# A change to a kernel

A Trainium2 kernel in raw Bass for eight cores. Each change is traced through the code before it is run; then its result is given, and at the end why.

## The inputs

From the reference program:

~~~python
D_MODEL = 1024
BATCH = 2
SEQ = 16384
DEPTH = 2
DEC_BATCH = 8
DEC_SEQ = 16
PAST_LEN = 1024
CHUNK = 64
WINDOW = 128
N_WIN_CHUNKS = WINDOW // CHUNK
HEAD_DIM = 64
N_Q_HEADS = 8
N_KV_HEADS = 2
GROUP = N_Q_HEADS // N_KV_HEADS
ATTN_WIDTH = N_Q_HEADS * HEAD_DIM
KV_WIDTH = N_KV_HEADS * HEAD_DIM
POOL_WINDOWS = (2, 4, 8, 16)
N_POOL_GROUPS = 4
POOL_WIDTH = 512
POOL_GROUP_DIM = POOL_WIDTH // N_POOL_GROUPS
POOL_MAXW = max(POOL_WINDOWS)
POOL_HIST = POOL_MAXW - 1
N_BRANCHES = 2
IN_WIDTH = ATTN_WIDTH + 2 * KV_WIDTH + POOL_WIDTH + N_BRANCHES * D_MODEL
D_FF = 2816
CONV_WIDTH = 3
CONV_HIST = CONV_WIDTH - 1
EPS = 1e-6
NEG_INF = -1e30
kernel_name = "hybrid_streaming_swa_pool_convffn_step"
def setup_inputs(seed: int = 0) -> dict:
    key = jax.random.key(seed)
    ks = jax.random.split(key, 24)
    def nrm(k, shape, scale):
        return jax.random.normal(k, shape, jnp.float32) * scale
    return {
        'x_prompt': nrm(ks[0], (BATCH, SEQ, D_MODEL), 1.0),
        'x_sample': nrm(ks[1], (DEC_BATCH, DEC_SEQ, D_MODEL), 1.0),
        'cache_k': nrm(ks[2], (DEPTH, DEC_BATCH, WINDOW, N_KV_HEADS, HEAD_DIM), 1.0),
        'cache_v': nrm(ks[3], (DEPTH, DEC_BATCH, WINDOW, N_KV_HEADS, HEAD_DIM), 1.0),
        'state_pool': nrm(ks[4], (DEPTH, DEC_BATCH, POOL_HIST, POOL_WIDTH), 1.0),
        'state_conv': nrm(ks[5], (DEPTH, DEC_BATCH, CONV_HIST, 2 * D_FF), 1.0),
        'norm_mix': 1.0 + nrm(ks[6], (DEPTH, D_MODEL), 0.05),
        'w_in': nrm(ks[7], (DEPTH, D_MODEL, IN_WIDTH), D_MODEL ** -0.5),
        'q_norm': 1.0 + nrm(ks[8], (DEPTH, HEAD_DIM), 0.05),
        'k_norm': 1.0 + nrm(ks[9], (DEPTH, HEAD_DIM), 0.05),
        'sinks': nrm(ks[10], (DEPTH, N_Q_HEADS), 1.0),
        'w_pool': nrm(ks[11], (DEPTH, N_POOL_GROUPS, POOL_GROUP_DIM, POOL_GROUP_DIM), POOL_GROUP_DIM ** -0.5),
        'pool_scale': 1.0 + nrm(ks[12], (DEPTH, POOL_WIDTH), 0.05),
        'w_br_attn': nrm(ks[13], (DEPTH, ATTN_WIDTH, D_MODEL), ATTN_WIDTH ** -0.5),
        'w_br_pool': nrm(ks[14], (DEPTH, POOL_WIDTH, D_MODEL), POOL_WIDTH ** -0.5),
        'gate_bias': nrm(ks[15], (DEPTH, N_BRANCHES, D_MODEL), 0.01),
        'w_out': nrm(ks[16], (DEPTH, D_MODEL, D_MODEL), D_MODEL ** -0.5),
        'norm_ffn': 1.0 + nrm(ks[17], (DEPTH, D_MODEL), 0.05),
        'w_up': nrm(ks[18], (DEPTH, D_MODEL, 2 * D_FF), D_MODEL ** -0.5),
        'conv_w': nrm(ks[19], (DEPTH, CONV_WIDTH, 2 * D_FF), CONV_WIDTH ** -0.5),
        'conv_b': nrm(ks[20], (DEPTH, 2 * D_FF), 0.01),
        'w_down': nrm(ks[21], (DEPTH, D_FF, D_MODEL), D_FF ** -0.5),
    }
~~~

## The kernel

This version passes the check below. Parts that the changes do not touch are left out, as marked.

~~~python
from contextlib import ExitStack
import numpy as np
import concourse.bass as bass
import concourse.mybir as mybir
from concourse.bass_utils import run_bass_kernel_spmd
F32 = mybir.dt.float32
BF16 = mybir.dt.bfloat16
ACTF = mybir.ActivationFunctionType
ALU = mybir.AluOpType
NCORES = 8
D = 1024
OWN_TILES = 32
# ... lines 13 to 16 left out
NSLOT = 6
UEL = 4096
# ... lines 19 to 22 left out
NGV = 4
NPTB = 3
NSQ = 3
XNW = 530
PW = 528
WINS = (2, 4, 8, 16)
HB = (66, 2)
OFF_G = {"n1": 0, "nk": 0, "n2": 8}
OFF_GB = [16, 24]
OFF_PS = 32
OFF_CW = [36, 80, 124]
OFF_CB, OFF_GQ, OFF_GK, OFF_SK = 168, 212, 213, 214
UNITS = (["kv", "pin", "q", "ya"] + [f"g{i}" for i in range(4)] + ["out0", "out1"] + [f"up{f}" for f in range(11)]
         + [f"dn{m}" for m in range(8)] + ["wb"])
# ... lines 37 to 43 stand in the diff
        self.step = step
        self.n = 0
        self.count = {}
    def tick(self, *key):
        self.n += self.step
        self.count[key] = self.n
        return self.sem
    def at(self, *key):
        return self.count.get(key, 0)
    def restart(self):
        self.n = 0
class Banks:
    def __init__(self, nc, es):
        self.full = [es.enter_context(nc.semaphore(f"full{b}")) for b in range(8)]
        self.free = [es.enter_context(nc.semaphore(f"free{b}")) for b in range(8)]
# ... lines 59 to 69 left out
    def of(self, *job):
        return self.place.get(job, (0, 0))
# ... lines 72 to 75 left out
    def wait_ge(self, sem, value):
        if value > self.seen.get(sem.num, 0):
            self.seen[sem.num] = value
            self.e.wait_ge(sem, value)
class Count:
    def wait_ge(self, *a, **k):
        return self
# ... lines 83 to 85 left out
    items = []
# ... lines 87 to 99 left out
        for gi, tiles in enumerate(takes):
# ... lines 101 to 114 left out
def build_nc():
    nc = bass.Bass("TRN2", target_bir_lowering=False)
    def din(name, shape, dt=F32):
        return nc.dram_tensor(name, list(shape), dt, kind="ExternalInput").ap()
    def dout(name, shape, dt=F32):
        return nc.dram_tensor(name, list(shape), dt, kind="ExternalOutput").ap()
    xT = din("xT", [D, NTOK + TS])
    wun = din("wun", [2 * NU, 128, UEL])
# ... lines 123 to 142 left out
    vs_o = dout("vs", [2, 128, 128])
    ps_o = dout("pso", [2, 128, 64])
# ... lines 145 to 150 stand in the diff
            return es.enter_context(nc.sbuf_tensor(name, list(shape), dt))
        x = [sb(f"x{i}", [128, 8, 512], F32) for i in range(2)]
        xn = [sb(f"xn{i}", [128, 8, XNW], BF16) for i in range(2)]
        mixT = sb("mixT", [128, 8, 512], BF16)
        mixF = mixT[:].rearrange("p k t -> p (k t)").bitcast(F32)
# ... lines 156 to 158 left out
        wslot = [sb(f"wslot{i}", [128, UEL], BF16) for i in range(NSLOT)]
        ybf = sb("ybf", [128, 4, 1024], BF16)
# ... lines 161 to 169 left out
        dT = sb("dT", [128, 4, 512], BF16)
        dF = dT[:].rearrange("p g t -> p (g t)").bitcast(F32)
        aT = sb("aT", [128, 4, 512], BF16)
        ksq = aT[:].rearrange("p h t -> p (h t)").rearrange("p (k c) -> p k c", k=8)
# ... lines 174 to 179 stand in the diff
        S4 = gvF[:, 2112:2112 + 3 * PW].rearrange("p (g t) -> p g t", g=3)
# ... lines 181 to 186 stand in the diff
        srt = [sb(f"srt{i}", [128, 512], F32) for i in range(2)]
        rstdk = srt[0][:, 0:256]
# ... lines 189 to 191 left out
        ctmp = acc[:, 0:NCH]
# ... lines 193 to 207 left out
        psb = [es.enter_context(nc.psum_tensor(f"psb{i}", [128, 512], F32)) for i in range(8)]
        def ev(name, step=1):
            return Ev(nc, es, name, step)
        P = Banks(nc, es)
        x_in = [[ev(f"x_in{b}{m}", 16) for m in range(8)] for b in range(2)]
        xs_in = ev("xs_in", 16)
        xk_in = ev("xk_in", 16)
        x_out = [[ev(f"x_out{b}{m}", 16) for m in range(8)] for b in range(2)]
        xs_out = ev("xs_out", 16)
        w_in = [ev(f"w_in{s}", 16) for s in range(NSLOT)]
        w_cast = [ev(f"w_cast{s}", 16) for s in range(NSLOT)]
        w_back = [ev(f"w_back{s}", 16) for s in range(NSLOT)]
        w_dram = [ev(f"w_dram{s}", 16) for s in range(4)]
        wp_in = ev("wp_in", 16)
        c_bones, c_cache = ev("c_bones", 16), ev("c_cache", 16)
        c_pv, c_hv, c_bias, c_hist = ev("c_pv", 16), ev("c_hv", 16), ev("c_bias", 16), ev("c_hist", 16)
# ... lines 224 to 229 stand in the diff
        headsq, headrs, part_v = ev("headsq"), ev("headrs"), ev("part_v")
        state_a = ev("state_a")
        carried, laid = ev("carried"), ev("laid")
        biased, recip = ev("biased"), ev("recip")
        pooled_s, pooled = ev("pooled_s"), ev("pooled")
        gated, mixed = ev("gated"), ev("mixed")
        conv_a, conv_v, histed, edged, gelud, acted, acted_v, edge_c = (
            ev("conv_a"), ev("conv_v"), ev("histed"), ev("edged"), ev("gelud"), ev("acted"), ev("acted_v"), ev("edge_c"))
# ... lines 238 to 244 stand in the diff
        items = make_items()
        NI = len(items)
        def pvc(l, off, n=1):
# ... lines 248 to 253 stand in the diff
        for u in ("q", "pin", "kv", "wb"):
# ... lines 255 to 262 stand in the diff
            d_ = [(it, f"up{f}") for f in range(11)] + [(it, f"dn{m}") for m in range(8)]
            STREAM += a_s + c_s + wb_ + d_
            RELEASE += a_r + c_r + wb_ + d_
# ... lines 266 to 276 left out
        def unit(w, it, u):
            s = SLOT[(it, u)]
            if from_input((it, u)):
                w.wait_ge(w_cast[s].sem, w_cast[s].at(it, u))
            else:
                w.wait_ge(w_in[s].sem, w_in[s].at(it, u))
            return wslot[s]
        def final_job(it, u):
# ... lines 285 to 289 left out
                return it, "q3"
            if u == "ya":
# ... lines 292 to 297 stand in the diff
                return it, "out", 4 * int(u[3]) + 3
            if u[:2] == "up":
                return it, "up", 2 * int(u[2:]) + 1, 1
            return it, "down", int(u[2:])
        def heads_of(g):
            return (["kk"] if g["lead"] else []) + ["k", "q0", "q1", "q2", "q3"]
# ... lines 304 to 352 left out
        def pe(e):
            w = Waits(e)
            def begin(*job):
                b, before = P.take(*job)
                w.wait_ge(P.free[b], before)
                return b
            def taken(*job):
                b, u = P.of(*job)
                w.wait_ge(P.free[b], u)
# ... lines 362 to 371 left out
                    w.wait_ge(squared.sem, squared.at(it, "n1", m))
# ... lines 373 to 405 left out
                        w.wait_ge(normed.sem, normed.at(it, "n1", k))
# ... lines 407 to 413 left out
                    w.wait_ge(normed.sem, normed.at(it, "n1", k))
                    ins = e.matmul(out=psb[b][0:n, c:c + 128], lhsT=xn[g["b"]][:, k, t["col"]:t["col"] + n], rhs=wv[:, k, 128:256],
                                   start=(k == 0), stop=(k == 7))
                if t is g["tiles"][-1]:
# ... lines 418 to 432 left out
                    w.wait_ge(normed.sem, normed.at(it, "n1", k))
# ... lines 434 to 456 left out
                it, tl = g["it"], g["tiles"]
# ... lines 458 to 487 left out
                if ti >= len(g["tiles"]):
                    return
                it, t = g["it"], g["tiles"][ti]
# ... lines 491 to 506 left out
                if ti >= len(g["tiles"]):
                    return
                it, t = g["it"], g["tiles"][ti]
# ... lines 510 to 524 left out
                if ti >= len(g["tiles"]):
                    return
                it, t = g["it"], g["tiles"][ti]
# ... lines 528 to 555 left out
            def down_first(g, n):
# ... lines 557 to 560 left out
                b1 = begin(g["it"], "down", 1)
# ... lines 562 to 578 left out
            def down_attend(g, n):
# ... lines 580 to 597 left out
                outs(n, 2)
                dens(n, 3)
# ... lines 600 to 607 stand in the diff
                        o = (m % 2) * 128 + (256 if br == 0 else 0)
                        b = begin(it, "g", br, m)
                        for k in range(8):
                            ins = e.matmul(out=psb[b][:, 0:N], lhsT=wg[:, k, o:o + 128], rhs=xb[:, k, 0:N], start=(k == 0), stop=(k == 7))
                        ins.then_inc(P.full[b], 1)
                        b = begin(it, "y", br, m)
                        if br:
                            w.wait_ge(pooled.sem, pooled.at(it))
# ... lines 616 to 618 left out
                            for k in range(4):
                                ins = e.matmul(out=psb[b][:, 0:N], lhsT=ybf[:, k, m * 128:m * 128 + 128], rhs=dT[:, k, 0:N], start=(k == 0), stop=(k == 3))
                        else:
                            for t in g["tiles"]:
                                taken(it, "ao", t["ti"])
                            wy = unit(w, it, "ya")[:].rearrange("p (k c) -> p k c", k=4)
                            for k in range(4):
                                ins = e.matmul(out=psb[b][:, 0:N], lhsT=wy[:, k, m * 128:m * 128 + 128], rhs=aT[:, k, 0:N], start=(k == 0), stop=(k == 3))
                        ins.then_inc(P.full[b], 1)
            def out_part(g, m, b, k0, k1):
                it, N = g["it"], g["N"]
                wo = unit(w, it, f"out{m // 4}")[:].rearrange("p (k c) -> p k c", k=8)
# ... lines 631 to 636 stand in the diff
            def out_proj(g, n):
                it = g["it"]
                bs = []
                for m in range(2):
                    bs.append(begin(it, "out", m))
# ... lines 642 to 652 left out
            def up(g):
                it, N, xb = g["it"], g["N"], xn[g["b"]]
                for j in range(22):
                    wu = unit(w, it, f"up{j // 2}")[:].rearrange("p (k c) -> p k c", k=8)
                    for half in range(2):
                        o = half * 256 + (j % 2) * 128
                        b = begin(it, "up", j, half)
                        for k in range(8):
                            w.wait_ge(normed.sem, normed.at(it, "n2", k))
                            ins = e.matmul(out=psb[b][:, 0:N], lhsT=wu[:, k, o:o + 128], rhs=xb[:, k, 0:N], start=(k == 0), stop=(k == 7))
# ... lines 663 to 680 left out
        def act(e):
            w = Waits(e)
            def preload(func):
                e.activation(out=dmy[:], in_=epst[:], func=func)
            def square(it, ni, m):
                g = items[it]
                N = g["N"]
                w.wait_ge(x_in[g["b"]][m].sem, x_in[g["b"]][m].at(it))
                if g["lead"]:
                    w.wait_ge(xs_in.sem, xs_in.at(it))
                if ni == "n2":
                    b, u = P.of(it, "out", m)
                    w.wait_ge(P.free[b], u)
                n = SQN[(it, ni, m)]
                if n >= NSQ:
                    pi, pn, pm = SQAT[n - NSQ]
                    w.wait_ge(summed.sem, summed.at(pi, pn, max(pm, 1)))
                e.activation(out=sqb[n % NSQ][:, 0:N], in_=x[g["b"]][:, m, 0:N], func=ACTF.Square).then_inc(squared.tick(it, ni, m), 1)
# ... lines 699 to 747 left out
                it, l, tl = g["it"], g["l"], g["tiles"]
# ... lines 749 to 770 left out
                for t in g["tiles"]:
# ... lines 772 to 794 left out
                it, tl = g["it"], g["tiles"]
# ... lines 796 to 821 left out
            def probs(g, ti):
                if ti >= len(g["tiles"]):
                    return
                it, t = g["it"], g["tiles"][ti]
                for si, s in enumerate(parts_of(t)):
                    n = s["n"]
                    oo = slice(s["o"], s["o"] + n)
                    for X in range(2):
                        nk = 128 if X == 0 else s["nk"]
                        for h in range(2):
                            b, u = P.of(it, "sc", ti, si, X, h)
# ... lines 833 to 838 stand in the diff
                if ti >= len(g["tiles"]):
                    return
                it, n = g["it"], g["tiles"][ti]["n"]
# ... lines 842 to 844 left out
                e.activation(out=rv, in_=rv, func=ACTF.Ln).then_inc(recip.tick(it, ti, "ln"), 1)
                w.wait_ge(recip.sem, recip.at(it, ti, "ln"))
                e.activation(out=rv, in_=rv, func=ACTF.Exp, scale=-1.0).then_inc(recip.tick(it, ti, "ex"), 1)
# ... lines 848 to 857 left out
            def attend(g):
# ... lines 859 to 861 left out
                probs(g, 2)
                recips(g, 1)
# ... lines 864 to 871 stand in the diff
                    w.wait_ge(pooled.sem, pooled.at(it))
                    w.wait_ge(mixed.sem, mixed.at(it, m - NGV))
                    for br in (1, 0):
                        b, u = P.of(it, "g", br, m)
                        w.wait_ge(P.full[b], u)
                        e.activation(out=gv[:, 2 * ub + br, 0:N], in_=psb[b][:, 0:N], func=ACTF.Sigmoid,
                                     bias=pvc(l, OFF_GB[br] + m, 1), scale=1.0).then_inc(P.free[b], 1)
# ... lines 879 to 894 left out
            def convolve(g):
                it, l, N = g["it"], g["l"], g["N"]
                def gelu(j):
                    ub = (it * 22 + j) % NGV
                    w.wait_ge(edged.sem, edged.at(it, j))
                    e.activation(out=gv[:, 2 * ub, 0:N], in_=gv[:, 2 * ub, 0:N], func=ACTF.Gelu).then_inc(gelud.tick(it, j), 1)
                for j in range(22):
                    n = it * 22 + j
                    ub = n % NGV
                    if j >= NGV:
                        w.wait_ge(acted.sem, acted.at(it, j - NGV))
                    for half in range(2):
# ... lines 907 to 909 left out
                        e.activation(out=gv[:, 2 * ub + half, 0:N], in_=psb[b][:, 0:N], func=ACTF.Identity, bias=pvc(l, OFF_CB + c, 1),
                                     scale=pvc(l, OFF_CW[2] + c, 1)).then_inc(conv_a.tick(it, c), 1)
# ... lines 912 to 939 left out
        def dve(e):
# ... lines 941 to 986 left out
                    for t in g["tiles"]:
# ... lines 988 to 1011 left out
                w.wait_ge(pooled.sem, pooled.at(g["it"] - 1))
                e.tensor_copy(out=pinT[:, :, 32:48], in_=psb[b][:, 0:64].rearrange("p (c t) -> p c t", c=4)).then_inc(P.free[b], 1)
            def pool_means(g):
# ... lines 1015 to 1019 left out
                for q in range(4):
                    b, u = P.of(it, "pin", q)
                    w.wait_ge(P.free[b], u)
                    for (a, z, d) in pin_pieces(g):
# ... lines 1024 to 1032 left out
                        for (c0, c1) in cuts:
                            s = slice(d + c0 - a, d + c1 - a)
                            ins = e.scalar_tensor_tensor(out=dT[:, q, c0:c1], in0=PSUMS[q][:, s], scalar=1.0 / WINS[q], in1=pinT[:, q, s],
                                                         op0=ALU.mult, op1=ALU.subtract)
                            ins.then_inc(pooled.tick(it) if q == 3 and c1 == N else pooled.tick(it, q, c0), 1)
            def bias(g, ti):
                if ti >= len(g["tiles"]):
                    return
                it, t = g["it"], g["tiles"][ti]
# ... lines 1042 to 1052 left out
            def den(g, ti):
                if ti >= len(g["tiles"]):
                    return
                it, n, l = g["it"], g["tiles"][ti]["n"], g["l"]
# ... lines 1057 to 1059 left out
                e.tensor_tensor(out=rden[ti][:, 0:4 * n].rearrange("p (h q) -> p h q", h=4),
                                in0=psb[b][:].rearrange("p (h q) -> p h q", h=4)[:, :, 0:n],
                                in1=esink[:, l * 4:l * 4 + 4].unsqueeze(2).to_broadcast([128, 4, n]), op=ALU.add).then_inc(P.free[b], 1)
            def attended(g, ti):
                if ti >= len(g["tiles"]):
                    return
                it, t = g["it"], g["tiles"][ti]
                n = t["n"]
                b, u = P.of(it, "ao", ti)
                w.wait_ge(P.full[b], u)
# ... lines 1070 to 1077 stand in the diff
                        b, u = P.of(it, "g", br, m)
                        w.wait_ge(P.free[b], u)
                        b, u = P.of(it, "y", br, m)
                        w.wait_ge(P.full[b], u)
                        v = gv[:, 2 * ub + br, 0:N]
                        e.tensor_tensor(out=v, in0=psb[b][:, 0:N], in1=v, op=ALU.mult).then_inc(P.free[b], 1)
# ... lines 1084 to 1086 left out
                    e.tensor_tensor(out=mixT[:, m, 0:N], in0=gv[:, 2 * ub, 0:N], in1=gv[:, 2 * ub + 1, 0:N], op=ALU.add).then_inc(mixed.tick(it, m), 1)
            def out_add(g, m):
                it, N, xb = g["it"], g["N"], g["b"]
                b, u = P.of(it, "out", m)
                w.wait_ge(P.full[b], u)
                w.wait_ge(normed.sem, normed.at(it, "n1", m))
# ... lines 1093 to 1150 left out
            def convolve(g):
# ... lines 1152 to 1165 left out
                for j in (20, 21):
                    ub = (it * 22 + j) % NGV
                    w.wait_ge(gelud.sem, gelud.at(it, j))
                    e.tensor_tensor(out=actT[:, j, 0:N], in0=gv[:, 2 * ub, 0:N], in1=gv[:, 2 * ub + 1, 0:N], op=ALU.mult).then_inc(acted_v.tick(it, j), 1)
            def down_add(g, m):
                it, N, xb = g["it"], g["N"], g["b"]
# ... lines 1172 to 1183 left out
                else:
                    v = x[xb][:, m, 0:N]
                    e.tensor_tensor(out=v, in0=psb[b][:, 0:N], in1=v, op=ALU.add).then_inc(P.free[b], 1)
            def down_attended(g, n):
# ... lines 1188 to 1197 left out
                bias(n, 3)
                down_add(g, 4)
                attended(n, 1)
                den(n, 2)
# ... lines 1202 to 1207 stand in the diff
                down_add(g, 7)
            w.wait_ge(c_hv.sem, c_hv.at(0))
            e.tensor_copy(out=hv64[:], in_=hvt[:, 0:1].to_broadcast([128, 64])).then_inc(c_hv64.tick(0), 1)
# ... lines 1211 to 1235 left out
        def cast_load(e, w, i):
            if i < NS and from_input(STREAM[i]):
# ... lines 1238 to 1240 left out
                e.dma_start(out=wslot[s][:, 0:n], in_=wun[items[it]["l"] * NU + UIDX[u], :, 0:n]).then_inc(w_cast[s].tick(it, u), 16)
        def plain_load(e, w, i):
            if i < NS and not from_input(STREAM[i]):
# ... lines 1244 to 1249 stand in the diff
                else:
                    for p in range(4):
                        w.wait_ge(w_dram[p].sem, w_dram[p].at(u))
                e.dma_start(out=wslot[s][:, 0:n], in_=wsc[l * NU + UIDX[u], :, 0:n]).then_inc(w_in[s].tick(it, u), 16)
        def write_back(e, w, it, u):
            if written_back((it, u)):
                s, n = SLOT[(it, u)], usize(u)
                w.wait_ge(w_cast[s].sem, w_cast[s].at(it, u))
                e.dma_start(out=wsc[UIDX[u], :, 0:n], in_=wslot[s][:, 0:n]).then_inc(w_back[s].tick(it, u), 16)
        CASTS = [(u, p) for u in UNITS if u != "wb" for p in range(4)]
        RPOS = {un: i for i, un in enumerate(RELEASE)}
        def pool(e):
# ... lines 1262 to 1274 left out
            def after(it, u):
                cast_load(e, w, RPOS[(it, u)] + NSLOT)
            def add_square(it, ni, m):
# ... lines 1278 to 1283 left out
                if m == 1:
                    e.tensor_tensor(out=acc[:, 0:N], in0=sqb[(n - 1) % NSQ][:, 0:N], in1=sq, op=ALU.add).then_inc(summed.tick(it, ni, m), 1)
                    return
                w.wait_ge(summed.sem, summed.at(it, ni, m - 1))
                if m == 7:
                    i = NORMS.index((it, ni))
                    if i > 0:
# ... lines 1291 to 1296 stand in the diff
                e.tensor_copy(out=pinT[:, :, 0:16], in_=pinhist[l][:]).then_inc(laid.tick(it), 1)
            def pool_sums(g, prev):
                it, W = g["it"], pin_width(g)
                if prev:
                    w.wait_ge(acted_v.sem, acted_v.at(prev["it"], 21))
                    w.wait_ge(acted.sem, acted.at(prev["it"], 19))
# ... lines 1303 to 1311 left out
                e.tensor_tensor(out=S2[:, :, 1:W], in0=pinT[:, :, 1:W], in1=pinT[:, :, 0:W - 1], op=ALU.add).then_inc(pooled_s.tick(it, 2), 1)
# ... lines 1313 to 1317 left out
                e.tensor_tensor(out=S4[:, 2, 15:W], in0=S2[:, 3, 15:W], in1=S2[:, 3, 7:W - 8], op=ALU.add).then_inc(pooled_s.tick(it), 1)
            def carry(g):
                if g["final"]:
                    return
                it, t, W = g["it"], g["tiles"][-1], pin_width(g)
# ... lines 1323 to 1331 left out
                b, u = P.of(it, "v")
                w.wait_ge(P.free[b], u)
# ... lines 1334 to 1339 stand in the diff
                cw0, cw1 = pvc(l, OFF_CW[0], NCH), pvc(l, OFF_CW[1], NCH)
# ... lines 1341 to 1346 stand in the diff
                    w.wait_ge(histed.sem, histed.at(it - 1, 43, "p"))
                e.tensor_tensor(out=corr[:, :, 0], in0=hs[:, :, 0], in1=cw0, op=ALU.mult).then_inc(edge_c.tick(it, 0), 1)
                e.tensor_tensor(out=ctmp[:, :], in0=hs[:, :, 1], in1=cw1, op=ALU.mult).then_inc(edge_c.tick(it, 1), 1)
                w.wait_ge(edge_c.sem, edge_c.at(it, 1))
                e.tensor_tensor(out=corr[:, :, 0], in0=corr[:, :, 0], in1=ctmp[:, :], op=ALU.add).then_inc(edge_c.tick(it, 2), 1)
                e.tensor_tensor(out=corr[:, :, 1], in0=hs[:, :, 1], in1=cw0, op=ALU.mult).then_inc(edge_c.tick(it), 1)
            def convolve(g):
                it, N = g["it"], g["N"]
                cv = corr[:].rearrange("p (h j) t -> p h j t", h=2)
                def product(j):
                    ub = (it * 22 + j) % NGV
                    w.wait_ge(gelud.sem, gelud.at(it, j))
                    e.tensor_tensor(out=actT[:, j, 0:N], in0=gv[:, 2 * ub, 0:N], in1=gv[:, 2 * ub + 1, 0:N], op=ALU.mult).then_inc(acted.tick(it, j), 1)
                w.wait_ge(edge_c.sem, edge_c.at(it))
                for j in range(22):
                    ub = (it * 22 + j) % NGV
                    for half in range(2):
                        b, u = P.of(it, "up", j, half)
                        w.wait_ge(P.free[b], u)
                    v = gv[:, 2 * ub:2 * ub + 2, 0:2]
# ... lines 1367 to 1372 stand in the diff
                        after(it, f"up{f}")
            e.memset(epst[:], EPS).then_inc(c_mem.tick("eps"), 1)
            e.memset(ones[:], 1.0 / D).then_inc(c_mem.tick("ones"), 1)
            cast_load(e, w, 0)
            e.dma_start(out=bones[:], in_=bones_d).then_inc(c_bones.tick(0), 16)
# ... lines 1378 to 1382 left out
            for l in range(2):
                e.dma_start(out=kcache[l][:], in_=ckT_d[l]).then_inc(c_cache.tick(1), 16)
                e.dma_start(out=Vcache[l][:], in_=cv_d[l]).then_inc(c_cache.tick(2), 16)
                e.dma_start(out=pinhist[l][:], in_=sph_d[l].rearrange("p (c t) -> p c t", c=4)).then_inc(c_cache.tick(0), 16)
# ... lines 1387 to 1392 left out
            for u in ("kv", "wb"):
                after(0, u)
            carry(items[0])
            for g in items:
# ... lines 1397 to 1411 stand in the diff
                for m in range(4, 8):
                    add_square(it, "n2", m)
                after(it, "out1")
# ... lines 1415 to 1432 left out
        def sp(e):
# ... lines 1434 to 1436 left out
            def after(it, u):
                r = RPOS[(it, u)]
                if r + 2 < NS:
                    write_back(e, w, *RELEASE[r + 2])
                plain_load(e, w, r + NSLOT)
# ... lines 1442 to 1460 left out
                b, u = P.of(it - 1, "ao", len(items[it - 1]["tiles"]) - 1)
# ... lines 1462 to 1491 left out
            def states_out(g):
                it, l = g["it"], g["l"]
                for t in g["tiles"]:
                    if is_state(t):
                        h = "s" if t["kind"] == "m" else "p"
                        w.wait_ge(state_a.sem, state_a.at(it, "pin", 3))
                        e.dma_start(out=(ps_o if h == "s" else po_o)[l], in_=p32[:].rearrange("p c t -> p (c t)")).then_inc(st_p.tick(l, h), 16)
                        w.wait_ge(state_a.sem, state_a.at(it, "v", h))
                        if h == "s":
                            e.dma_start(out=vs_o[l, 128 - TS:128, :], in_=v32[0:TS, :]).then_inc(st_v.tick(l, h), 16)
                        else:
                            e.dma_start(out=vo_o[l], in_=v32[:, :]).then_inc(st_v.tick(l, h), 16)
                        b, u = P.of(it, "k")
                        w.wait_ge(P.free[b], u)
                        e.dma_start(out=(kTs_o if h == "s" else kTo_o)[l], in_=kn32[:, 0:TS if h == "s" else 128]).then_inc(st_k.tick(l, h), 16)
            def conv_out(g):
                it, l = g["it"], g["l"]
                for t in g["tiles"]:
                    if is_state(t):
# ... lines 1511 to 1516 stand in the diff
            for m in range(8):
                load(items[0], m)
            pool_matrix(items[0])
            e.dma_start(out=cfix[:], in_=cfix_d).then_inc(c_fix.tick(0), 16)
            for X, src in enumerate((biasA_d, biasB_d)):
                e.dma_start(out=actF[:, X * 1024:(X + 1) * 1024], in_=src.rearrange("p h q -> p (h q)")).then_inc(c_bias.tick(X), 16)
            for l in range(2):
                e.dma_start(out=hist[("s", l)][:], in_=scT_d[l]).then_inc(c_hist.tick(l), 16)
            for un in RELEASE[0:2]:
                write_back(e, w, *un)
            for u in ("q", "pin", "kv", "wb"):
                after(0, u)
            states_out(items[0])
            for m in range(8):
                load(items[1], m)
            for g in items:
# ... lines 1533 to 1540 stand in the diff
                after(it, "out1")
                if n:
                    for u in ("q", "pin", "kv"):
                        after(n["it"], u)
                    if n["lead"]:
                        after(n["it"], "wb")
                    states_out(n)
                if it == 2:
# ... lines 1549 to 1556 stand in the diff
                    store(g, m)
                    after(it, f"dn{m}")
                    if far and m > 1 and not g["lead"]:
                        load(far, m - 2)
                if g["lead"]:
                    store_samples(g)
                    w.wait_ge(xs_out.sem, xs_out.at(g["l"]))
# ... lines 1564 to 1575 left out
        with nc.Block() as block:
            @block.tensor
            def _(e):
                pe(e)
            @block.scalar
            def _(e):
                act(e)
            @block.vector
            def _(e):
                dve(e)
            @block.gpsimd
            def _(e):
                pool(e)
            @block.sync
            def _(e):
# ... lines 1591 to 1670 left out
    wun = _pack_units(f(w_in), f(w_pool), f(w_br_attn), f(w_br_pool), f(w_out), f(w_up), f(w_down))
# ... lines 1672 to 1721 left out
~~~

## The check

Each version is built for the chip and then run in the instruction-level simulator with its race detector on. The run must end, and the outputs must be finite and agree with the reference within bounds. A version can fail by a data race, a semaphore race, a deadlock, NaN or inf, wrong values, a read of memory that it has not written, or a refusal by the build. The simulator fills memory that was never written with NaN and refuses most reads of bytes that still belong to an earlier tile.

## Change 1, to the kernel above

~~~diff
--- before.py
+++ after.py
@@ -37,7 +37,7 @@
 UIDX = {u: i for i, u in enumerate(UNITS)}
 NU = len(UNITS)
 def usize(u):
-    return 2048 if u == "kv" else 2816 if u[:2] == "dn" else UEL
+    return 3584 if u[0] == "h" else 2048 if u == "kv" else 2816 if u[:2] == "dn" else UEL
 class Ev:
     def __init__(self, nc, es, name, step=1):
         self.sem = es.enter_context(nc.semaphore(name))
@@ -145,6 +145,7 @@
     cs_o = dout("cso", [2, 128, NCH, 2])
     xmid = nc.dram_tensor("xmid", [D, NTOK + TS], F32, kind="Internal").ap()
     wsc = nc.dram_tensor("wsc", [2 * NU, 128, UEL], BF16, kind="Internal").ap()
+    wsh = nc.dram_tensor("wsh", [8, 128, 3584], BF16, kind="Internal").ap()
     es = ExitStack()
     with es:
         def sb(name, shape, dt):
@@ -174,6 +175,9 @@
         PTa = sb("PT", [128, NPTB * 2048], BF16)
         PT = [PTa[:, i * 2048:(i + 1) * 2048].rearrange("p (x g h q) -> p x g h q", x=2, g=2, h=4) for i in range(NPTB)]
         xk = PTa[:, 0:4096].bitcast(F32).rearrange("p (k c) -> p k c", k=8)
+        sums_in = PTa[:, 0:4096].bitcast(F32).rearrange("p (k b c) -> p k b c", k=8, b=2)
+        sums_out = PTa[:, 4096:6144].rearrange("p (s k c) -> p s k c", s=4, k=4)
+        Tsum = PTa[:, 2048:6144].rearrange("p (s k t) -> p s k t", s=4, k=4)
         gv = sb("gv", [128, 2 * NGV, 512], F32)
         gvF = gv[:].rearrange("p k t -> p (k t)")
         S2 = gvF[:, 0:4 * PW].rearrange("p (g t) -> p g t", g=4)
@@ -181,6 +185,7 @@
         PSUMS = [S2[:, 0, :], S4[:, 0, :], S2[:, 2, :], S4[:, 2, :]]
         sqb = [sb(f"sqb{i}", [128, 512], BF16) for i in range(NSQ)]
         acc = sb("acc", [128, 512], F32)
+        acck = acc[:].rearrange("p (k c) -> p k c", k=4)
         accb = sb("accb", [128, 512], BF16)
         rstd = sb("rstd", [128, 512], F32)
         hsq = [sb(f"hsq{i}", [128, 512], BF16) for i in range(2)]
@@ -224,6 +229,8 @@
         st_k, st_v, st_p, st_c = ev("st_k", 16), ev("st_v", 16), ev("st_p", 16), ev("st_c", 16)
         st_cp = ev("st_cp", 16)
         c_fix = ev("c_fix", 16)
+        h_in, h_out, h_cast, hsum = ev("h_in", 16), ev("h_out", 16), ev("h_cast", 16), ev("hsum")
+        tsum, mixed_p = ev("tsum"), ev("mixed_p")
         c_mem, c_hv64, a_tab = ev("c_mem"), ev("c_hv64"), ev("a_tab")
         squared, summed, rooted, normed = ev("squared"), ev("summed"), ev("rooted"), ev("normed")
         ksquared, krooted, knormed = ev("ksquared"), ev("krooted"), ev("knormed")
@@ -238,7 +245,7 @@
         added = ev("added")
         wscaled = ev("wscaled")
         events = [v for b in range(2) for v in x_in[b] + x_out[b]] + w_in + w_cast + w_back + w_dram + [
-            c_fix, xs_in, xk_in, xs_out, wp_in, c_bones, c_cache, c_pv, c_hv, c_bias, c_hist, st_k, st_v, st_p, st_c, st_cp,
+            h_in, h_out, h_cast, hsum, tsum, mixed_p, c_fix, xs_in, xk_in, xs_out, wp_in, c_bones, c_cache, c_pv, c_hv, c_bias, c_hist, st_k, st_v, st_p, st_c, st_cp,
             c_mem, c_hv64, a_tab, squared, summed, rooted, normed, ksquared, krooted, knormed, headsq, headrs, part_v,
             state_a, carried, laid, biased, recip, pooled_s, pooled, gated, mixed, conv_a, conv_v, histed, edged, gelud,
             acted, acted_v, edge_c, added, wscaled]
@@ -248,6 +255,10 @@
             return pv[:, l * PVL + off: l * PVL + off + n]
         def nxt(g):
             return items[g["it"] + 1] if g["it"] + 1 < NI else None
+        def seven_products(g):
+            return g["l"] == 1 and not g["lead"]
+        MIXP = 6
+        SUMS = {3: (0, 1), 4: (2, 3), 5: (4, 5), 6: (6, 7)}
         STREAM, RELEASE = [], []
         for u in ("kv", "q", "pin", "wb"):
             STREAM.append((0, u))
@@ -255,8 +266,9 @@
             RELEASE.append((0, u))
         for g in items:
             it, n = g["it"], nxt(g)
-            a_s = [(it, u) for u in ("ya", "g0", "g1", "g2", "g3", "out0", "out1")]
-            a_r = [(it, u) for u in ("g0", "g1", "g2", "g3", "ya", "out0", "out1")]
+            gate_units = [f"h{m}" for m in range(8)] if seven_products(g) else ["g0", "g1", "g2", "g3"]
+            a_s = [(it, u) for u in gate_units[:1] + ["ya"] + gate_units[1:] + ["out0", "out1"]]
+            a_r = [(it, u) for u in gate_units + ["ya", "out0", "out1"]]
             c_s = [(it + 1, u) for u in ("kv", "q", "pin")] if n else []
             c_r = [(it + 1, u) for u in ("q", "pin", "kv")] if n else []
             wb_ = [(it + 1, "wb")] if n and n["lead"] else []
@@ -292,6 +304,8 @@
                 return it, "y", 0, 7
             if u == "wb":
                 return it, "yb", 3, 1
+            if u[0] == "h":
+                return it, "h3", int(u[1])
             if u[0] == "g":
                 return it, "g", 0, 2 * int(u[1]) + 1
             if u[:3] == "out":
@@ -600,8 +614,55 @@
                 down(g, 6)
                 outs(n, 3)
                 down(g, 7)
+            def branch(g, br, m):
+                it, N = g["it"], g["N"]
+                b = begin(it, "y", br, m)
+                if br:
+                    w.wait_ge(pooled.sem, pooled.at(it))
+                    for k in range(4):
+                        ins = e.matmul(out=psb[b][:, 0:N], lhsT=ybf[:, k, m * 128:m * 128 + 128], rhs=dT[:, k, 0:N], start=(k == 0), stop=(k == 3))
+                else:
+                    for t in g["tiles"]:
+                        taken(it, "ao", t["ti"])
+                    wy = unit(w, it, "ya")[:].rearrange("p (k c) -> p k c", k=4)
+                    for k in range(4):
+                        ins = e.matmul(out=psb[b][:, 0:N], lhsT=wy[:, k, m * 128:m * 128 + 128], rhs=aT[:, k, 0:N], start=(k == 0), stop=(k == 3))
+                ins.then_inc(P.full[b], 1)
+            def gates_seven(g):
+                it, H = g["it"], g["N"] // 2
+                xb = xn[g["b"]]
+                def product(m, i, b, c):
+                    wh = unit(w, it, f"h{m}")[:, 0:3584].rearrange("p (s k c) -> p s k c", s=7, k=4)
+                    s = (0, 1, 6, 2, 3, 4, 5)[i - 1]
+                    for k in range(4):
+                        if i < 4:
+                            kk, h = ((k, 0), (4 + k, 0), (4 + k, 1))[i - 1]
+                            rhs = xb[:, kk, h * H:h * H + H]
+                        else:
+                            j = (3, 0, 1, 2)[i - 4]
+                            w.wait_ge(tsum.sem, tsum.at(it, j))
+                            rhs = Tsum[:, j, k, 0:H]
+                        ins = e.matmul(out=psb[b][:, c:c + H], lhsT=wh[:, s, k, :], rhs=rhs, start=(k == 0), stop=(k == 3))
+                    return ins
+                for m in range(8):
+                    b1 = begin(it, "h1", m)
+                    product(m, 1, b1, 0).then_inc(P.full[b1], 1)
+                    b2 = begin(it, "h2", m)
+                    product(m, 2, b2, 0)
+                    b4 = begin(it, "h4", m)
+                    product(m, 3, b4, 0)
+                    product(m, 6, b2, H).then_inc(P.full[b2], 1)
+                    b3 = begin(it, "h3", m)
+                    product(m, 5, b3, 0)
+                    product(m, 4, b4, H).then_inc(P.full[b4], 1)
+                    product(m, 7, b3, H).then_inc(P.full[b3], 1)
+                    branch(g, 1, m)
+                    branch(g, 0, m)
             def gates(g):
                 it, N, xb = g["it"], g["N"], xn[g["b"]]
+                if seven_products(g):
+                    gates_seven(g)
+                    return
                 for m in range(8):
                     wg = unit(w, it, f"g{m // 2}")[:].rearrange("p (k c) -> p k c", k=8)
                     for br in (1, 0):
@@ -631,6 +692,7 @@
                 o = (m % 4) * 128
                 for k in range(k0, k1):
                     w.wait_ge(mixed.sem, mixed.at(it, k))
+                    w.wait_ge(mixed_p.sem, mixed_p.at(it, k))
                     ins = e.matmul(out=psb[b][:, 0:N], lhsT=wo[:, k, o:o + 128], rhs=mixT[:, k, 0:N], start=(k == 0), stop=(k == 7))
                 if k1 == 8:
                     ins.then_inc(P.full[b], 1)
@@ -833,6 +895,9 @@
                             w.wait_ge(P.full[b], u)
                             if it == 0:
                                 w.wait_ge(knormed.sem, knormed.at(it, 7))
+                            if it - 1 in SUMS:
+                                w.wait_ge(h_out.sem, h_out.at(SUMS[it - 1][1]))
+                                w.wait_ge(h_cast.sem, h_cast.at(SUMS[it - 1][1]))
                             e.activation(out=PT[ti % NPTB][0:nk, X, h, :, oo], in_=psb[b][0:nk, 0:4 * n].rearrange("p (h q) -> p h q", h=4),
                                          func=ACTF.Exp, scale=0.125).then_inc(P.free[b], 1)
             def recips(g, ti):
@@ -864,8 +929,36 @@
                 probs(g, 3)
                 recips(g, 2)
                 recips(g, 3)
+            def gates_seven(g, n):
+                it, l, N = g["it"], g["l"], g["N"]
+                H = N // 2
+                todo = [(n["it"], "n1", m) for m in range(8)] if n else []
+                def sigmoid(m):
+                    for row, br in ((1, 0), (0, 1)):
+                        v = gv[:, 2 * (m % NGV) + row, 0:N]
+                        b, u = P.of(it, "h4", m)
+                        w.wait_ge(P.free[b], u)
+                        e.activation(out=v, in_=v, func=ACTF.Sigmoid, bias=pvc(l, OFF_GB[br] + m, 1), scale=1.0).then_inc(state_a.tick(it, "g", br, m), 1)
+                w.wait_ge(pooled.sem, pooled.at(it))
+                for m in range(9):
+                    if m < 8:
+                        b, u = P.of(it, "h1", m)
+                        w.wait_ge(mixed_p.sem, mixed_p.at(it, m - NGV))
+                        w.wait_ge(P.full[b], u)
+                        e.activation(out=gv[:, 2 * (m % NGV) + 1, H:N], in_=psb[b][:, 0:H], func=ACTF.Copy).then_inc(P.free[b], 1)
+                    if m > 0:
+                        sigmoid(m - 1)
+                        for _ in range(0 if m < 4 else 1 if m == 4 else 2):
+                            if todo:
+                                square(*todo.pop(0))
+                while todo:
+                    square(*todo.pop(0))
+                preload(ACTF.Ln)
             def gates(g, n):
                 it, l, N = g["it"], g["l"], g["N"]
+                if seven_products(g):
+                    gates_seven(g, n)
+                    return
                 todo = [(n["it"], "n1", m) for m in range(8)] if n else []
                 for m in range(8):
                     ub = m % NGV
@@ -1070,8 +1163,65 @@
                 w.wait_ge(recip.sem, recip.at(it, ti, "ex"))
                 e.tensor_tensor(out=aT[:, :, t["col"]:t["col"] + n], in0=psb[b][:].rearrange("p (h q) -> p h q", h=4)[:, :, 0:n],
                                 in1=rden[ti][:, 0:4 * n].rearrange("p (h q) -> p h q", h=4), op=ALU.mult).then_inc(P.free[b], 1)
+            def column_sums(g):
+                it, H = g["it"], g["N"] // 2
+                xb = xn[g["b"]]
+                b11, b12, b21, b22 = xb[:, 0:4, 0:H], xb[:, 0:4, H:2 * H], xb[:, 4:8, 0:H], xb[:, 4:8, H:2 * H]
+                b, u = P.of(it, "ao", 2)
+                w.wait_ge(P.full[b], u)
+                w.wait_ge(normed.sem, normed.at(it, "n1", 7))
+                t1, t2, t3, t4 = (Tsum[:, j, :, 0:H] for j in range(4))
+                e.tensor_tensor(out=t1, in0=b12, in1=b11, op=ALU.subtract).then_inc(tsum.tick(it, 0), 1)
+                w.wait_ge(tsum.sem, tsum.at(it, 0))
+                e.tensor_tensor(out=t2, in0=b22, in1=t1, op=ALU.subtract).then_inc(tsum.tick(it, 1), 1)
+                e.tensor_tensor(out=t3, in0=b22, in1=b12, op=ALU.subtract).then_inc(tsum.tick(it, 2), 1)
+                w.wait_ge(tsum.sem, tsum.at(it, 1))
+                e.tensor_tensor(out=t4, in0=b21, in1=t2, op=ALU.subtract).then_inc(tsum.tick(it, 3), 1)
+            def gates_seven(g):
+                it, N = g["it"], g["N"]
+                H = N // 2
+                def pair(b):
+                    return psb[b][:, 0:N].rearrange("p (x t) -> p x t", x=2)
+                def gated_branches(m):
+                    ub = m % NGV
+                    for row, br in ((1, 0), (0, 1)):
+                        v = gv[:, 2 * ub + row, 0:N]
+                        w.wait_ge(state_a.sem, state_a.at(it, "g", br, m))
+                        b, u = P.of(it, "y", br, m)
+                        w.wait_ge(P.full[b], u)
+                        e.tensor_tensor(out=v, in0=psb[b][:, 0:N], in1=v, op=ALU.mult).then_inc(P.free[b], 1)
+                    if m >= MIXP:
+                        for br in (0, 1):
+                            b, u = P.of(it, "y", br, m)
+                            w.wait_ge(P.free[b], u)
+                        e.tensor_tensor(out=mixT[:, m, 0:N], in0=gv[:, 2 * ub, 0:N], in1=gv[:, 2 * ub + 1, 0:N], op=ALU.add).then_inc(mixed.tick(it, m), 1)
+                for m in range(8):
+                    ub = m % NGV
+                    base = 2 * ub * 512
+                    cross = gvF[:, base + H:base + 1024 - H].rearrange("p (x t) -> p x t", x=2)[:, :, 0:H]
+                    fresh = gv[:, 2 * ub + 1, H:N]
+                    low = gv[:, 2 * ub + 1, 0:H]
+                    (b1, u1), (b2, u2), (b3, u3), (b4, u4) = (P.of(it, f"h{i}", m) for i in range(1, 5))
+                    w.wait_ge(P.free[b1], u1)
+                    w.wait_ge(P.full[b2], u2)
+                    e.tensor_tensor(out=gv[:, 2 * ub:2 * ub + 2, 0:H], in0=pair(b2), in1=fresh.unsqueeze(1).to_broadcast([128, 2, H]),
+                                    op=ALU.add).then_inc(P.free[b2], 1)
+                    if m > 0:
+                        gated_branches(m - 1)
+                    w.wait_ge(P.free[b2], u2)
+                    w.wait_ge(P.full[b3], u3)
+                    e.tensor_tensor(out=cross, in0=pair(b3), in1=low.unsqueeze(1).to_broadcast([128, 2, H]), op=ALU.add).then_inc(part_v.tick(it, "u", m), 1)
+                    w.wait_ge(part_v.sem, part_v.at(it, "u", m))
+                    e.tensor_tensor(out=fresh, in0=psb[b3][:, 0:H], in1=low, op=ALU.add).then_inc(P.free[b3], 1)
+                    w.wait_ge(P.free[b3], u3)
+                    w.wait_ge(P.full[b4], u4)
+                    e.tensor_tensor(out=cross, in0=pair(b4), in1=cross, op=ALU.add).then_inc(P.free[b4], 1)
+                gated_branches(7)
             def gates(g):
                 it, N = g["it"], g["N"]
+                if seven_products(g):
+                    gates_seven(g)
+                    return
                 for m in range(8):
                     ub = m % NGV
                     for br in (1, 0):
@@ -1202,6 +1352,8 @@
                 down_add(g, 5)
                 attended(n, 2)
                 den(n, 3)
+                if seven_products(n):
+                    column_sums(n)
                 pool_means(n)
                 down_add(g, 6)
                 attended(n, 3)
@@ -1244,6 +1396,11 @@
                 it, u = STREAM[i]
                 s, n, l = SLOT[(it, u)], usize(u), items[it]["l"]
                 released(w, i)
+                if u[0] == "h":
+                    w.wait_ge(h_out.sem, h_out.at(int(u[1])))
+                    w.wait_ge(h_cast.sem, h_cast.at(int(u[1])))
+                    e.dma_start(out=wslot[s][:, 0:n], in_=wsh[int(u[1])]).then_inc(w_in[s].tick(it, u), 16)
+                    return
                 if l == 0:
                     first = (UIDX[u] % 3, u)
                     w.wait_ge(w_back[SLOT[first]].sem, w_back[SLOT[first]].at(*first))
@@ -1291,6 +1448,12 @@
                         b, u = P.of(*NORMS[i - 1])
                         w.wait_ge(P.full[b], u)
                 e.tensor_tensor(out=(acc if m < 7 else accb)[:, 0:N], in0=acc[:, 0:N], in1=sq, op=ALU.add).then_inc(summed.tick(it, ni, m), 1)
+            def mix(g, m):
+                it, N, ub = g["it"], g["N"], m % NGV
+                for br in range(2):
+                    b, u = P.of(it, "y", br, m)
+                    w.wait_ge(P.free[b], u)
+                e.tensor_tensor(out=mixT[:, m, 0:N], in0=gv[:, 2 * ub, 0:N], in1=gv[:, 2 * ub + 1, 0:N], op=ALU.add).then_inc(mixed_p.tick(it, m), 1)
             def pool_history(g):
                 it, l = g["it"], g["l"]
                 w.wait_ge(c_cache.sem, c_cache.at(0))
@@ -1334,6 +1497,26 @@
                 b, u = P.of(it, "ao", ti)
                 w.wait_ge(P.full[b], u)
                 e.tensor_copy(out=Vcar[0][:], in_=Vw[:, ti, :]).then_inc(carried.tick(it, "v"), 1)
+            def weight_sums(m, i):
+                a11, a12, a21, a22 = sums_in[:, 0:4, 0, :], sums_in[:, 4:8, 0, :], sums_in[:, 0:4, 1, :], sums_in[:, 4:8, 1, :]
+                w.wait_ge(h_in.sem, h_in.at(m))
+                if i == 0:
+                    e.dma_start(out=wsh[m][:, 0:1024].rearrange("p (k c) -> p k c", k=8), in_=sums_in[:, :, 0, :]).then_inc(h_cast.tick(m, 0), 16)
+                    e.dma_start(out=wsh[m][:, 1024:1536].rearrange("p (k c) -> p k c", k=4), in_=a22).then_inc(h_cast.tick(m), 16)
+                    e.tensor_tensor(out=acck, in0=a21, in1=a22, op=ALU.add).then_inc(hsum.tick(m, 0), 1)
+                    return
+                w.wait_ge(hsum.sem, hsum.at(m, i - 1))
+                if i == 1:
+                    ins = e.tensor_copy(out=sums_out[:, 0], in_=acck)
+                elif i == 2:
+                    ins = e.tensor_tensor(out=acck, in0=acck, in1=a11, op=ALU.subtract)
+                elif i == 3:
+                    ins = e.tensor_copy(out=sums_out[:, 1], in_=acck)
+                elif i == 4:
+                    ins = e.tensor_tensor(out=sums_out[:, 2], in0=a11, in1=a21, op=ALU.subtract)
+                else:
+                    ins = e.tensor_tensor(out=sums_out[:, 3], in0=a12, in1=acck, op=ALU.subtract)
+                ins.then_inc(hsum.tick(m, i), 1)
             def edges(g):
                 it, l, hid = g["it"], g["l"], g["hid"]
                 hs = hist[(hid, l)]
@@ -1341,6 +1524,8 @@
                 w.wait_ge(c_pv.sem, c_pv.at(0))
                 w.wait_ge(edged.sem, edged.at(it - 1, 21))
                 w.wait_ge(summed.sem, summed.at(it, "n2", 7))
+                if it - 1 in SUMS:
+                    w.wait_ge(hsum.sem, hsum.at(SUMS[it - 1][1], 5))
                 if hid == "s":
                     w.wait_ge(c_hist.sem, c_hist.at(1))
                 else:
@@ -1367,6 +1552,8 @@
                     e.tensor_tensor(out=v, in0=v, in1=cv[:, :, j, :], op=ALU.add).then_inc(edged.tick(it, j), 1)
                     if 0 < j < 21:
                         product(j - 1)
+                    if it in SUMS and j % 10 in (2, 3, 4, 5, 6, 7) and j < 20:
+                        weight_sums(SUMS[it][j // 10], j % 10 - 2)
                     if j % 2:
                         f = j // 2
                         casts(g, 1 if f % 2 else 2)
@@ -1397,15 +1584,18 @@
                 it, n = g["it"], nxt(g)
                 todo = [(n["it"], "n1", m) for m in range(8)] if n else []
                 for m in range(8):
+                    if seven_products(g) and 0 < m <= MIXP:
+                        mix(g, m - 1)
                     for _ in range(0 if m < 3 else 1 if m == 3 else 2):
                         if todo:
                             add_square(*todo.pop(0))
                     if m % 2 == 0:
                         casts(g)
-                    elif m < 7:
+                    elif m < 7 and not seven_products(g):
                         after(it, f"g{m // 2}")
-                for u in ("g3", "ya"):
-                    after(it, u)
+                if not seven_products(g):
+                    after(it, "g3")
+                    after(it, "ya")
                 for m in range(4):
                     add_square(it, "n2", m)
                 after(it, "out0")
@@ -1511,6 +1701,17 @@
                         h = "s" if t["kind"] == "m" else "p"
                         w.wait_ge(histed.sem, histed.at(it, 43, h))
                         e.dma_start(out=(cs_o if h == "s" else co_o)[l], in_=hist[(h, l)][:]).then_inc(st_c.tick(it, h), 16)
+            def load_gate_weights(it, m):
+                b, u = P.of(it, "ao", len(items[it]["tiles"]) - 1)
+                w.wait_ge(P.full[b], u)
+                if m > 0:
+                    w.wait_ge(hsum.sem, hsum.at(m - 1, 5))
+                    w.wait_ge(h_cast.sem, h_cast.at(m - 1))
+                src = wun[NU + UIDX[f"g{m // 2}"]].rearrange("p (k b a c) -> p k b a c", k=8, b=2, a=2)
+                e.dma_start(out=sums_in, in_=src[:, :, :, m % 2, :]).then_inc(h_in.tick(m), 16)
+            def store_sums(m):
+                w.wait_ge(hsum.sem, hsum.at(m, 5))
+                e.dma_start(out=wsh[m][:, 1536:3584].rearrange("p (s k c) -> p s k c", s=4, k=4), in_=sums_out).then_inc(h_out.tick(m), 16)
             load_keys(items[0])
             e.dma_start(out=pv[:], in_=pvec).then_inc(c_pv.tick(0), 16)
             e.dma_start(out=hvt[:], in_=hv_d).then_inc(c_hv.tick(0), 16)
@@ -1533,8 +1734,9 @@
                 it, n = g["it"], nxt(g)
                 if n and n["lead"]:
                     load_keys(n)
-                for u in ("g0", "g1", "g2", "g3", "ya"):
+                for u in [f"h{m}" for m in range(8)] if seven_products(g) else ["g0", "g1", "g2", "g3"]:
                     after(it, u)
+                after(it, "ya")
                 if n and n["lead"]:
                     pool_matrix(n)
                 after(it, "out0")
@@ -1549,8 +1751,15 @@
                     for l in range(2):
                         e.dma_start(out=vs_o[l, 0:128 - TS, :], in_=cv_d[l, TS:128]).then_inc(st_cp.tick("v", l), 16)
                         e.dma_start(out=kcp_o[l], in_=cktm_d[l, TS:128, :]).then_inc(st_cp.tick("k", l), 16)
+                if it in SUMS:
+                    load_gate_weights(it, SUMS[it][0])
                 for f in range(11):
                     after(it, f"up{f}")
+                    if it in SUMS and f == 4:
+                        store_sums(SUMS[it][0])
+                        load_gate_weights(it, SUMS[it][1])
+                    elif it in SUMS and f == 9:
+                        store_sums(SUMS[it][1])
                 conv_out(g)
                 far = items[it + 2] if it + 2 < NI else None
                 for m in range(8):
~~~

### Trace

1. Hunks in order.
- `usize` gives 3584 for "h" units.
- `wsh` is a DRAM scratch of 8 x [128, 3584] BF16.
- Views `sums_in` (PTa 0:4096), `sums_out` (PTa 4096:6144), `Tsum` (PTa 2048:6144) and `acck` (over `acc`); no new SBUF.
- Semaphores `h_in, h_out, h_cast, hsum, tsum, mixed_p`, added to `events`.
- `seven_products`, `MIXP = 6`, `SUMS`; STREAM and RELEASE use h0..h7; `final_job` gains "h3".
- PE: `branch`, `gates_seven`, and a `mixed_p` wait in `out_part`.
- ACT: h_out and h_cast waits in `probs`; `gates_seven`.
- DVE: `column_sums`, `gates_seven`.
- SP/Pool: h loads, `mix`, `weight_sums`, a wait in `edges`, `load_gate_weights`, `store_sums`.

2. View sizes. 4096 bf16 is 2048 fp32 = 8·2·128 for `sums_in`. 2048 = 4·4·128 for `sums_out`. 4096 = 4·4·256 for `Tsum`, with H = 256 at N = 512. All fit.

3. Is the algebra right? `src[:, :, :, m % 2, :]` has b=0 for br 1 and b=1 for br 0, as `o = (m % 2) * 128 + (256 if br == 0 else 0)` says. Stored s: 0 A11, 1 A12, 2 A22, 3 S1=A21+A22, 4 S2=S1-A11, 5 S3=A11-A21, 6 S4=A12-S2. The tuple `(0, 1, 6, 2, 3, 4, 5)` gives P1=A11·B11, P2=A12·B21, P3=S4·B22, P4=A22·T4, P5=S1·T1, P6=S2·T2, P7=S3·T3. T4 is B21-T2, so P4 is added. DVE forms [P2|P6]+P1 = C11 and U2, then [P5|P7]+U2 = U4 and U3, then P5+U3 = C22, then [P3|P4] added = C12 and C21. Row 0 is br 1, as the sigmoid and multiply take it. Correct.

4. In-place `cross`: x=0 reads all of `low` before x=1 overwrites it elementwise. With an fp32 PSUM input the instruction runs at 1x, so no two-port split disturbs this. The later steps wait on `part_v` "u" and on `P.free[b3]`. Closed.

5. Two products in one bank: does the second start=True spoil the first? In b2, P2 in columns 0:H is complete before P6 starts in H:2H. The Trainium skill's PSUM page says `first_mm` clears bits of the bank and not data, and nothing more is accumulated into P2. `P.full[b2]` fires only after P6; b4 and b3 are alike. No reader meets a writer.

6. Bank progress: six jobs per m. DVE frees y(m-1) after h2(m), so six live banks suffice: two y and four h, at most eight. The allocator's body is left out; a rotation over eight asks h1(m) for y1(m-2), freed in DVE's trip m-1. Closed on that reading.

7. ACT against Pool in the gates. ACT m=4 waits for mix 0, done in Pool trip 1. Pool trip 3 does mix 2 and then square 0, which ACT issues at m=4. Pool trip 6 does mix 5 and squares 5, 6, which ACT issues at m=7 after mix 3. No cycle. Mixes 0..5 run on Pool and 6, 7 on DVE; `out_part` waits on both counters.

8. Weight slots. Relative STREAM: h0, ya, h1..h7, out0, out1; RELEASE: h0..h7, ya, out0, out1. h5 sits at 6 and needs release 0 (h0); h7 at 8 needs h2; out0 at 9 needs h3. Product 7 is the last use, matching `(it, "h3", m)`. `plain_load` returns for h before using `UIDX`. `written_back` and `from_input` are left out, so whether they exclude h cannot be seen.

9. `Tsum` covers PT slots 1 and 2. `column_sums` waits for full "ao" 2, which follows outs of tiles 1 and 2 in PE order; tile 3 is in slot 0. T2 and T4 wait for their inputs. The next item's probs wait for "sc" jobs issued after the PE products. Closed.

10. `sums_in`, SUMS item 3 (units 0, 1). The load waits for the last "ao" of the item, so PE is done with PT. Unit 1's load waits `hsum.at(0, 5)` and `h_cast.at(0)`, covering Pool's reads and both cast DMAs. h_cast reaches 32 per unit and units do not overlap, so its counts are unambiguous. Closed.

11. `acc`: `weight_sums` i=0 follows `edge_c.at(it)`; i=1..5 each wait for hsum i-1. Does the next item's n1 sum write `acc` before the `edges` wait? Its squares come from ACT after `probs` waited on h_out, which follows hsum 5. Closed through that chain.

12. `sums_out`, by hand for item 3. Pool j=2..7 runs unit 0, i=0..5: i=1 writes `sums_out[:, 0]`, i=3, 4, 5 write the rest. SP at f=4 runs `store_sums(0)`: it waits hsum(0,5) and issues the DMA reading all of `sums_out`, incrementing h_out to 16. SP goes straight on to `load_gate_weights(3, 1)`, which waits "ao", hsum(0,5) and h_cast(0). None of those is h_out(0). Pool at j=12 waits `h_in.at(1)` and does i=0; at j=13 it waits hsum(1,0) and executes `e.tensor_copy(out=sums_out[:, 0], in_=acck)`. What makes the store's read finish first?

13. Candidates. Waits on h_out are in `probs` (next item, during the down phase) and in the h loads (layer 1); both come after j=13. Pool's own waits at j=8..13 are on up banks, gelud, h_in and hsum, plus `casts`, whose body is left out. PE, ACT and DVE in the up phase hear from SP only through weight loads, whose semaphores are separate. So no printed semaphore path runs from h_out=16 to the j=13 copy. The same holds at j=14..17, and for units 3, 5 and 7. Units 2, 4 and 6 are safe, because the previous item's h_out passed through `probs` and "ao" to SP.

14. Can queue order stand in? Store and load are both issued from SP over 128 partitions. The Trainium skill's DMA page says a later descriptor on one queue of one engine completes only after earlier ones have finished reading, which makes damage on silicon unlikely here. The same page says nothing orders DMAs across engines, completion is not FIFO per issuing engine, and the completion semaphore is the ordering an author has. A detector working by semaphores sees a DMA read of `sums_out` and a Pool write with no edge. Whether it credits queue order is not printed.

15. SP blocking: at f=4 SP waits for Pool j=7, with units through up10 already requested, so PE can reach it. At f=9 it waits for j=17, likewise reachable. No deadlock.

16. Weighing: the arithmetic, banks, slots and gate ordering hold. The open fault is the second unit of each SUMS item overwriting `sums_out` while the first unit's store to `wsh` has no awaited completion. It is present in the orderings of every run, first at item 3, before any h unit is used. The forecast is a reported data race on those bytes; a pass remains possible if same-queue read order is credited.

Verdict before the run: it fails with a data race (chance of passing: 30 in 100).

### Result

The version passed the check.

## Why change 1 passed

A near version deadlocked:

~~~text
DeadlockException: Deadlock detected!
simulate(): machine quiescent with 5 timeline(s) still parked — deadlock:
  Core 0: PE waits for ACT, ACT waits for PE.
  Core 0: PE is stuck at I-12212 (EventSemaphore, just before kernel.py:623): free6 (Sem114) is 173 and must be >= 174. ACT I-26187 (Activation, kernel.py:947) would add 1, but comes 6 instructions after I-26181, where ACT is stuck; 134 more instructions would add to it.
  Core 0: ACT is stuck at I-26181 (EventSemaphore, just before kernel.py:947): full0 (Sem100) is 175 and must be >= 176. PE I-12227 (Matmult, kernel.py:645) would add 1, but comes 15 instructions after I-12212, where PE is stuck; 140 more instructions would add to it.
[cut]
~~~

From that version to this one:

~~~diff
--- before.py
+++ after.py
@@ -937,5 +937,6 @@
                     for row, br in ((1, 0), (0, 1)):
                         v = gv[:, 2 * (m % NGV) + row, 0:N]
-                        w.wait_ge(gated.sem, gated.at(it, "sum", m))
+                        b, u = P.of(it, "h4", m)
+                        w.wait_ge(P.free[b], u)
                         e.activation(out=v, in_=v, func=ACTF.Sigmoid, bias=pvc(l, OFF_GB[br] + m, 1), scale=1.0).then_inc(state_a.tick(it, "g", br, m), 1)
                 w.wait_ge(pooled.sem, pooled.at(it))
@@ -1215,5 +1216,5 @@
                     w.wait_ge(P.free[b3], u3)
                     w.wait_ge(P.full[b4], u4)
-                    e.tensor_tensor(out=cross, in0=pair(b4), in1=cross, op=ALU.add).then_inc(gated.tick(it, "sum", m), 1)
+                    e.tensor_tensor(out=cross, in0=pair(b4), in1=cross, op=ALU.add).then_inc(P.free[b4], 1)
                 gated_branches(7)
             def gates(g):
~~~

The tightest place is the reuse of banks in the seven-product gates. Each m takes six jobs in the order h1, h2, h4, h3, y1, y0, and every take must be matched by one increment of that bank's free counter. For h4 it is the last line of a DVE trip: `e.tensor_tensor(out=cross, in0=pair(b4), in1=cross, op=ALU.add).then_inc(P.free[b4], 1)`. The sigmoid waits on the same count, so one increment both frees the bank and announces the finished sums.

The near version sent that increment to `gated.tick(it, "sum", m)`. PE stops in `branch` with free6 at 173 where 174 is needed, and ACT waits on full0 for a PE product that comes later. The allocator's body is left out. If banks rotate over eight, y1(1) falls eight jobs after h4(0), and with that in bank 6, h1(2) falls in bank 0. Both agree with the message. The two versions differ in no other bank increment, so the release that is missing is h4's; on this reading of the rotation it is that of h4(0).

`sums_out` is kept safe by `w.wait_ge(h_in.sem, h_in.at(m))`: the second unit's load is issued behind the store on SP. By the DMA page's rules both use k = 16, and each engine's strongly ordered increment follows its earlier writes, which include the store's.

On a chip. No chip run of this version is shown, and a pass in the simulator leaves that open.

The trace in hindsight. Step 13 went wrong. It listed h_in among Pool's waits, then said that no printed semaphore path runs from h_out=16 to the copy at j=13. That is true of h_out itself, but the step did not ask what the awaited h_in count implies for the store issued before that load. In SP's order `store_sums(SUMS[it][0])` comes directly before `load_gate_weights(SUMS[it][1])`, and `weight_sums` waits for the full count of that load before touching `sums_out`.

Step 14 gave the rule about earlier reads being finished, then set it aside because nothing orders DMAs across engines and completion is not FIFO per issuing engine. The page draws that last warning for DMAs of different k. The step's claim that the read and the Pool write have no edge between them overlooks the wait on h_in. Here both transfers lead with 128 partitions, so k is 16 on each, and the strongly ordered increment on every engine answers the point about sixteen independent engines. The pass shows no race reported; that the checker credits this same path is likely, not printed. Step 16 ranked this as the open fault, and the passing version does not have it.

Step 6 traced only h1(m) against y1(m-2). It did not recount who frees h4, the count on which the near version hung. The recounted slots, mixes and squares of steps 7 and 8 hold.

To carry over. When a change adds PSUM jobs, match every bank taken with exactly one free increment by its last reader, even where another event already announces that result. Before calling a DMA source unprotected, check whether the writer waits for the full count of a later DMA on the same queue that uses the same engines.
